# A change to a kernel

A Trainium2 kernel in Tile. Each change is traced through the code before it is run; then its result is given, and at the end why.

## The inputs

From the reference program:

~~~python
D_MODEL = 1024
BATCH = 1
SEQ = 512
DEPTH = 1
CHUNK = 64
Q_BLOCK = 128
EPS = 1e-6
D_MIX = D_MODEL
M_HEADS = 4
M_WIDTH = D_MIX // 2
M_HEAD_DIM = M_WIDTH // M_HEADS
CONV_WIDTH = 4
A_HEADS = 4
A_WIDTH = D_MIX - M_WIDTH
A_HEAD_DIM = A_WIDTH // A_HEADS
A_QK_DIM = A_HEAD_DIM // 2
IN_SIZES = (2 * M_WIDTH, M_WIDTH, M_WIDTH, M_HEADS, M_HEADS, A_WIDTH, A_WIDTH, A_WIDTH)
IN_COLS = sum(IN_SIZES)
IN_SPLITS = tuple(int(s) for s in np.cumsum(IN_SIZES)[:-1])
N_GROUPS = 4
EXPERTS_PER_GROUP = 8
N_EXPERTS = N_GROUPS * EXPERTS_PER_GROUP
TOP_K = 2
D_EXPERT = D_MODEL // 2
MOE_BLOCK = 256
GRID_W = 64
CTX_LEN = 256
D_HYENA = 512
D_GLA = D_MODEL - D_HYENA
GLA_HEADS = 4
GLA_DK = D_GLA // 2
GLA_DV = D_GLA
GLA_HEAD_DK = GLA_DK // GLA_HEADS
GLA_HEAD_DV = GLA_DV // GLA_HEADS
GATE_RANK = 16
GATE_NORMALIZER = 16.0
GLA_CHUNK = 64
SHORT_CONV = 3
FILTER_EMB = 33
FILTER_BANDS = (FILTER_EMB - 1) // 2
FILTER_HIDDEN = 64
FAST_DECAY_PCT = 0.3
SLOW_DECAY_PCT = 1.5
def setup_inputs(seed=0):
    out = dict(first_inputs(seed))
    for name, value in second_inputs(seed + 1).items():
        if name != "x":
            out[name + "_2"] = value
    return out
def setup_inputs(seed=0):
    import zlib
    import numpy as np
    out = dict(_drawn_inputs(seed))
    spreads = {}
    factors = {'b_igate': 64.0,
     'conv_b': 4.113,
     'm_norm_w': 3.022,
     'q_norm_w': 5.212,
     'k_norm_w': 4.299,
     'lambda_q1': 4.993,
     'a_norm_w': 3.586,
     'norm2_w': 3.468,
     'b_group': 5.609,
     'b_expert': 4.018,
     'ctx_2': 5.178,
     'c_ctx_2': 6.718,
     'norm_mlp_2': 20.085,
     'conv_b_2': 20.797,
     'gk_w_fwd_2': 3.276,
     'gk_b_fwd_2': 8.0,
     'gk_w_bwd_2': 3.329,
     'gk_b_bwd_2': 8.0,
     'gla_norm_2': 54.879,
     'norm_mix_2': 2.826,
     'filt_b1_2': 8.0,
     'filt_b2_2': 4.702,
     'filt_b3_2': 4.83,
     'filt_freq_2': 8.0}
    for name, (base, spread) in spreads.items():
        noise = np.random.default_rng([zlib.crc32(name.encode()), seed]).standard_normal(out[name].shape)
        drawn = base * np.exp(spread * noise) if base else spread * noise
        out[name] = __import__('jax').numpy.asarray(drawn.astype(out[name].dtype))
    for name, factor in factors.items():
        out[name] = (out[name] * factor).astype(out[name].dtype)
    return out
~~~

## The kernel

This version passes the check below. Parts that the changes do not touch are left out, as marked.

~~~python
import contextlib
import itertools
import math
import numpy as np
import concourse.bass as bass
import concourse.tile as tile
from concourse import mybir
from concourse.bass import ds
F32 = mybir.dt.float32
F32R = mybir.dt.float32r
BF = mybir.dt.bfloat16
I32 = mybir.dt.int32
AF = mybir.ActivationFunctionType
OP = mybir.AluOpType
# ... lines 15 to 17 left out
NST, DBL, MID, NMAX = 34, 4, 24, 15
SPEC = 13
ORDER = "uuutssgududssududu"
LAST = "uuutssuddddssuuuu"
# ... lines 22 to 31 left out
def rsqrt(g, pool, ss, n, scale, tag):
    *steps, y = rsqrt_steps(g, pool, ss, n, scale, tag)
    for f in steps:
        f()
    return y
def rsqrt_steps(g, pool, ss, n, scale, tag):
# ... lines 38 to 42 left out
    def last():
        g.last = nc.vector.scalar_tensor_tensor(y, t, 1.5, y, op0=OP.add, op1=OP.mult).ins
# ... lines 45 to 51 left out
def roots(g, v, tts):
    V = g.nc.vector
    s1, a, y, t = ([v[:, tt, i:i + 1] for tt in tts] for i in range(1, 5))
# ... lines 55 to 60 left out
    for _ in range(3):
# ... lines 62 to 65 left out
def split_psum(g, hi, lo, ps, scale=None):
# ... lines 67 to 69 left out
        nc.vector.tensor_tensor(lo, ps, hi, op=OP.subtract)
    else:
        nc.scalar.activation(hi, ps, AF.Copy, scale=scale)
        nc.vector.scalar_tensor_tensor(lo, ps, scale, hi, op0=OP.mult, op1=OP.subtract)
def ring(g, kind, shape, dt):
    if kind == "raw" and g.once and g.turn[kind] == g.once[0][0]:
        return g.once.pop(0)[1]
    pools = g.rings[kind]
    pool, tag, bufs = pools[g.turn[kind] % len(pools)]
    g.turn[kind] += 1
    if pool is not g.resid:
        return pool.tile(shape, dt, name=tag, tag=tag, bufs=bufs)
    if bufs == 0:
        g.xraw = pool.tile([128, 2, 2, 512], F32, name="xr", tag=tag, bufs=1)
    return g.xraw[:, bufs]
def xtile(g, shape, name, dt=F32R):
    g.turn_x += 1
    return g.moe.tile(shape, dt, name=name, tag=f"xg{g.turn_x % 3}", bufs=1)
def set_rings(g, extra=(), base=True):
    g.rings = {"raw": [(g.wst, "wraw", g.nraw)] * g.nraw if base else [], "hi": [(g.wst, "whi", g.nhl)], "lo": [(g.wst, "wlo", g.nhl)]}
    g.turn = dict.fromkeys(g.rings, 0)
    for pool, tag, nr, nh in extra:
        g.rings["raw"] += [(pool, tag + "r", nr)] * nr
        if nh:
            g.rings["hi"].append((pool, tag + "h", nh))
            g.rings["lo"].append((pool, tag + "l", nh))
def wload(g, w, k0, nk, c0, ncol):
    raw = ring(g, "raw", [128, 2, 512], F32)
    g.nc.sync.dma_start(raw[:, :nk, :ncol], w[k0:k0 + nk * 128, c0:c0 + ncol].rearrange("(a p) c -> p a c", p=128))
    return raw
def wchunk(g, w, k0, nk, c0, ncol, raw=None, to=None):
    nc = g.nc
    if raw is None:
        raw = wload(g, w, k0, nk, c0, ncol)
# ... lines 104 to 111 left out
    g.nc.tensor.matmul(ps, ah, bh, start=start, stop=False)
    g.nc.tensor.matmul(ps, al, bh, start=False, stop=False)
    g.nc.tensor.matmul(ps, ah, bl, start=False, stop=stop)
def dense_nat(g, xh, xl, w, c0, ncol, evac, nkt=8, kt0=0, ntt=4, tail=0, pre=None, to=None):
# ... lines 116 to 125 left out
        for tt in range(ntt):
# ... lines 127 to 129 left out
    if tail:
        last = [wchunk(g, w, (kt0 + c) * 128, 2, c0, ncol, to=to and [t[:, c - end:c - end + 2, :] for t in to])
                for c in range(end, nkt, 2)]
        for tt in range(ntt):
            for i, (hi, lo) in enumerate(last):
                part(tt, end + 2 * i, hi, lo)
            evac(tt, acc[tt][:, :ncol])
def dense_tr(g, xh, xl, w, c0, ntile, evac, nkt=8, M=128, N=512, first=False):
    acc = [g.ps.tile([128, 512], F32, name="acc", tag="acc", bufs=4) for _ in range(ntile)]
# ... lines 139 to 143 left out
    if first:
        begin = 4
        hl = [wchunk(g, w, c * 128, 2, c0, ntile * M) for c in (0, 2)]
        for n in (slice(0, N // 2), slice(N // 2, N)):
            for c in (0, 2):
                for j in range(ntile):
                    part(j, c, *hl[c // 2], n)
# ... lines 151 to 160 left out
def setup(g):
# ... lines 162 to 169 left out
    g.identf = g.const.tile([128, 128], F32, name="identf")
# ... lines 171 to 173 left out
class Rows:
    def __init__(self, g, name, n):
        self.t = [g.resid.tile([128, 2, n], F32, name=name + i, tag="x" + i, bufs=1) for i in "ab"]
    def __getitem__(self, i):
        return self.t[i[1] // 2][i[0], i[1] % 2, i[2]]
def load_x(g, src):
    g.x = Rows(g, "x", 1024)
    for tt in range(4):
        g.nc.sync.dma_start(g.x[:, tt, :], src[tt * 128:tt * 128 + 128, :])
def mixer1(g, mp):
    nc, A = g.nc, g.A
    xh = g.ahl.tile([128, 8, 512], F32R, name="xh", tag="ahi", bufs=1)
    xl = g.ahl.tile([128, 8, 512], F32R, name="xl", tag="alo", bufs=1)
    w_in = A["w_in"][0]
    def big(name, slot=None):
        return mp.tile([128, 4 * 516], F32, name=name, tag="n8" + (slot or name), bufs=1)
    xT = [big(f"xT{i}", sl)[:, :2048].rearrange("p (a b) -> p a b", a=4) for i, sl in enumerate(("av", "o"))]
    pre = []
    for c in range(0, 8, 2):
        nc.sync.dma_start(xT[c // 4][:, c % 4:c % 4 + 2, :], A["l_xT"][:, c:c + 2, :])
        pre.append(wload(g, w_in, c * 128, 2, 2056, 512))
    load_x(g, A["x"][0])
    x = g.x
    nc.sync.dma_start(g.identf, A["c_ident"])
    def front():
        for c in range(0, 8, 2):
            for kt in (c, c + 1):
                t, sc = xT[kt // 4][:, kt % 4, :], col(g, "norm1_w", kt)
                nc.scalar.activation(xh[:, kt, :], t, AF.Copy, scale=sc)
                nc.vector.scalar_tensor_tensor(xl[:, kt, :], t, sc, xh[:, kt, :], op0=OP.mult, op1=OP.subtract)
# ... lines 204 to 206 left out
    def row_scale():
        ss = mp.tile([128, 4], F32, name="ss1")
        for tt in range(4):
            scr = mp.tile([128, 1024], F32, name="scr4", tag="p", bufs=4)
            if tt % 2:
                nc.vector.scalar_tensor_tensor(scr, x[:, tt, :], 1.0, x[:, tt, :], op0=OP.mult, op1=OP.mult,
                                               accum_out=ss[:, tt:tt + 1])
            else:
                nc.scalar.activation(scr, x[:, tt, :], AF.Square, accum_out=ss[:, tt:tt + 1])
        g.r1 = rsqrt(g, mp, ss, 4, 1.0 / 1024, "r1")
    def row_scale_row(r1):
        pr = g.ps.tile([128, 512], F32, name="pr", tag="t", bufs=4)
        for tt in range(4):
            dg = mp.tile([128, 128], F32, name="dg", tag="dg", bufs=2)
            nc.vector.tensor_scalar(dg, g.identf, r1[:, tt:tt + 1], None, op0=OP.mult)
# ... lines 222 to 231 left out
    def side():
        mod_setup(g)
        yield
    side = side()
    def step():
        next(side, None)
    g.side = front()
    fill(g)
    dense_nat(g, xh, xl, w_in, 2056, 512, nat(aq), pre=pre)
    g.side = ada(g, mp, range(4), 4, "ada")
# ... lines 242 to 259 left out
    for d in range(2):
        c = slice(32 * d, 32 * d + 4)
        nc.vector.tensor_copy(ghi[:, :, c], graw[:, :, d, :])
        nc.vector.tensor_tensor(glo[:, :, c], graw[:, :, d, :], ghi[:, :, c], op=OP.subtract)
    pg = g.ps.tile([128, 512], F32, name="pg", tag="t", bufs=4)
    for kt in range(8):
        mm3(g, pg[:36, :], ghi[:, kt, :], glo[:, kt, :], xh[:, kt, :], xl[:, kt, :], kt == 0, kt == 7)
    step()
    dense_nat(g, xh, xl, w_in, 3080, 512, nat(av))
    step()
    gates = mlstm_gates(g, mp, pg, gb, rb)
    o = big("o")[:, :2048].rearrange("p (a b) -> p a b", a=4)
    step()
# ... lines 273 to 282 stand in the diff
        nc.gpsimd.memset(dst[:, :, 0:4], 0.0)
        def f(j, ps):
            ch = base + j
            u = dst[:, j, :]
            nc.vector.tensor_tensor(u[:, 4:516], ps, rb, op=OP.mult)
            cv = mp.tile([128, 512], F32, name="cv", tag="cv", bufs=2)
            nc.scalar.activation(cv, u[:, 1:513], AF.Identity, scale=col(g, "conv_w", ch), bias=col(g, "conv_b", ch))
            for k in range(1, 4):
                nc.vector.scalar_tensor_tensor(cv, u[:, k + 1:k + 513], col(g, "conv_w", k * 8 + ch), cv, op0=OP.mult, op1=OP.add)
            th = mp.tile([128, 512], F32, name="th", tag="cu", bufs=2)
            nc.scalar.activation(th, cv, AF.Tanh, scale=0.5)
            nc.vector.scalar_tensor_tensor(u[:, 4:516], th, 1.0, cv, op0=OP.add, op1=OP.mult)
        return f
# ... lines 296 to 303 left out
    def evo(tt, ps):
        nr = g.r1h
        nc.scalar.activation(mo[:, tt, :], ps, AF.Tanh, scale=nr[:, tt:tt + 1])
# ... lines 307 to 311 left out
    yh = g.ahl.tile([128, 8, 512], F32R, name="yh", tag="ahi", bufs=1)
    yl = g.ahl.tile([128, 8, 512], F32R, name="yl", tag="alo", bufs=1)
    for src, kt0, nm in ((o, 4, "a_norm_w"), (hm, 0, "m_norm_w")):
        if nm == "a_norm_w":
            sc = mp.tile([128, 1], F32, name="anw")
            nc.vector.tensor_scalar(sc, col(g, nm), 1.0 - LAMBDA_INIT, None, op0=OP.mult)
        else:
            sc = col(g, nm)
        for h in range(4):
            pt = g.ps.tile([128, 512], F32, name="pt", tag="acc" if kt0 else "t", bufs=4)
            for tt in range(4):
                nc.tensor.transpose(pt[:, tt * 128:tt * 128 + 128], src[:, tt, h * 128:h * 128 + 128], g.identf)
            split_psum(g, yh[:, kt0 + h, :], yl[:, kt0 + h, :], pt, sc)
# ... lines 325 to 328 left out
def add_w_out(g, yh, yl, kt0):
    nc = g.nc
    w_out = g.A["w_out"][0]
    for dh in range(2):
        def add(tt, ps, dh=dh):
            xs = g.x[:, tt, dh * 512:dh * 512 + 512]
            nc.vector.tensor_tensor(xs, ps, xs, op=OP.add)
            if kt0 == 0 and dh == 1:
                nc.gpsimd.dma_start(g.xs[tt * 128:tt * 128 + 128, :], g.x[:, tt, :])
        dense_nat(g, yh, yl, w_out, dh * 512, 512, add, nkt=4, kt0=kt0, tail=2 * (kt0 == 0 and dh == 1))
def group_rms(g, mp, src, n, D, scale, tag, big):
    nc = g.nc
    sq = big("sq")[:, :2048].rearrange("p (a b) -> p a b", a=4)
    nc.scalar.activation(sq, src, AF.Square)
    ss = mp.tile([128, n], F32, name=tag + "s", tag=tag + "s")
    nc.vector.tensor_reduce(ss, sq.rearrange("p a (b c) -> p (a b) c", c=D), axis=AX.X, op=OP.add)
    r = rsqrt(g, mp, ss, n, scale, tag)
    v = src.rearrange("p a (b c) -> p (a b) c", c=D)
    nc.vector.tensor_tensor(v, v, r[:, :, None].to_broadcast([128, n, D]), op=OP.mult)
def attention(g, mp, aq, ak, av, o, big):
    nc, A = g.nc, g.A
    lv = mp.tile([128, 4, 64], F32, name="lv", tag="graw", bufs=1)
    nc.scalar.dma_start(lv.rearrange("p a b -> p (a b)"), A["l_lambda"].to_broadcast([128, 256]))
    ld = mp.tile([128, 4], F32, name="ld")
    for i in range(2):
        nc.vector.scalar_tensor_tensor(lv[:, 2 * i, :], lv[:, 2 * i, :], 1.0, lv[:, 2 * i + 1, :], op0=OP.mult,
                                       op1=OP.mult, accum_out=ld[:, i:i + 1])
# ... lines 356 to 367 left out
    qz = big("qz", "sq")[:, :2048].rearrange("p (i c t) -> p i c t", i=2, c=2)
    nc.gpsimd.memset(qz, 0.0)
    for h in range(4):
        hs = slice(h * 128, h * 128 + 128)
        pq = g.ps.tile([128, 512], F32, name="pq", tag="t", bufs=4)
        for tt in range(4):
            nc.tensor.transpose(pq[:, tt * 128:tt * 128 + 128], aq[:, tt, hs], g.identf)
# ... lines 375 to 379 left out
        for tt in range(4):
            nc.tensor.transpose(pk[:, tt * 128:tt * 128 + 128], ak[:, tt, hs], g.identf)
        kT = mp.tile([128, 512], F32, name="kT", tag="kT", bufs=2)
        nc.vector.tensor_scalar(kT, pk, col(g, "k_norm_w"), None, op0=OP.mult)
        for qt in range(4):
# ... lines 385 to 387 left out
            for c in range(2):
# ... lines 389 to 392 left out
                nc.scalar.activation(p[:, c, :n], s[:, :n], AF.Exp, bias=st[:, c:c + 1], accum_out=st[:, 2 + c:3 + c])
# ... lines 394 to 398 left out
            for kb in range(qt + 1):
                nc.tensor.transpose(pa[:, kb * 128:kb * 128 + 128], p[:, 0, kb * 128:kb * 128 + 128], g.identf)
            at = mp.tile([128, 512], F32, name="at", tag="at", bufs=2)
# ... lines 402 to 407 left out
def mlstm_gates(g, mp, pg, gb, rb):
# ... lines 409 to 417 left out
    nc.scalar.activation(sp, sp, AF.Exp, scale=-1.0)
# ... lines 419 to 421 left out
    one = g.ones[0:4, 0:1].to_broadcast([4, 512])
    nc.vector.tensor_tensor_scan(B, one, lf, 0.0, op0=OP.mult, op1=OP.add)
    nc.vector.tensor_tensor(ig, ig, B, op=OP.subtract)
    M = lf
# ... lines 426 to 432 left out
    for tt in range(4):
# ... lines 434 to 441 left out
def mlstm(g, mp, gates, mq, mk, v1, mo, hm, big):
    nc, A = g.nc, g.A
    ac, em, Mh, Ml = gates
    for h in range(4):
# ... lines 446 to 452 left out
        for s in range(4):
            t0 = s * 128
# ... lines 455 to 461 left out
        for tt in range(4):
# ... lines 463 to 475 left out
def routing_setup(g):
# ... lines 477 to 487 left out
    g.iota = p.tile([128, 256], F32, name="iota")
    nc.gpsimd.iota(g.iota, pattern=[[1, 256]], base=0, channel_multiplier=0, allow_small_or_imprecise_dtypes=True)
    g.jm = g.gap.tile([128, 8], F32, name="jm")
    nc.vector.tensor_scalar(g.jm, g.iota[:, 0:8], -16.0, None, op0=OP.add)
    g.before = g.gap.tile([128, 128], BF, name="before")
# ... lines 493 to 495 left out
def routing_rows(g):
    nc, x, tp = g.nc, g.x, g.gap
    ss = tp.tile([128, 4], F32, name="ss2")
# ... lines 499 to 501 left out
    hl = g.ahl.tile([128, 4, 1024], F32R, name="hl", tag="alo", bufs=1)
    for tt in range(4):
# ... lines 504 to 512 left out
    for tt in range(4):
        if tt == 3:
            scales(3, 1)
        for i in range(2):
            pt = g.ps.tile([128, 512], F32, name="pt", tag="t", bufs=4)
# ... lines 518 to 528 left out
    for t in range(4):
        if t == 3:
            h.append(g.gap1.tile([128, 1024], F32, name="h", tag="y", bufs=2))
# ... lines 532 to 535 left out
    for t0, n in ((0, 3), (3, 1)):
        nc.vector.tensor_tensor(lg[:, t0:t0 + n], pl[t0 // 3][:, t0 * 36:(t0 + n) * 36].rearrange("p (a b) -> p a b", b=36),
                                r2[:, t0:t0 + n, None].to_broadcast([128, n, 36]), op=OP.mult)
    g.hh, g.hl, g.lg = hh, hl, lg
def routing(g, first):
    nc, tp, p, lg = g.nc, g.gap, g.moe, g.lg
    nc.vector.tensor_tensor(lg, lg, g.bge[:, None, :].to_broadcast([128, 4, 36]), op=OP.add)
    def new(shape, name, dt=F32):
        return tp.tile(shape, dt, name=name)
# ... lines 545 to 548 left out
    V = nc.vector
    gl = lg[:, :, 0:4]
    gm = new([128, 4], "gm")
    V.tensor_reduce(gm, gl, axis=AX.X, op=OP.max)
    gd = new([128, 4, 4], "gd")
    V.tensor_tensor(gd, gl, bc(gm, 4), op=OP.subtract)
    gc = new([128, 4, 4], "gc")
    V.scalar_tensor_tensor(gc, gd, 0.0, jm(4), op0=OP.is_equal, op1=OP.mult)
    gi = new([128, 4], "gi")
    V.tensor_reduce(gi, gc, axis=AX.X, op=OP.min)
    go = new([128, 4, 4], "go")
    V.tensor_tensor(go, jm(4), bc(gi, 4), op=OP.is_equal)
# ... lines 561 to 565 left out
    V.tensor_reduce(m1, ei, axis=AX.X, op=OP.max)
    V.tensor_tensor(ei, ei, bc(m1, 8), op=OP.subtract)
    c8 = new([128, 4, 8], "c8")
    V.scalar_tensor_tensor(c8, ei, 0.0, jm(8), op0=OP.is_equal, op1=OP.mult)
# ... lines 570 to 575 left out
    V.tensor_reduce(m2, ei, axis=AX.X, op=OP.max)
    V.tensor_tensor(ei, ei, bc(m2, 8), op=OP.subtract)
    V.scalar_tensor_tensor(c8, ei, 0.0, jm(8), op0=OP.is_equal, op1=OP.mult)
# ... lines 579 to 582 left out
    V.scalar_tensor_tensor(v1, ik, 64.0, v1, op0=OP.mult, op1=OP.add)
# ... lines 584 to 590 left out
    for tt in range(4):
# ... lines 592 to 594 left out
    for tt in range(4):
        nc.tensor.matmul(pc[:, 128:160], g.ones_b, both[:, tt, :], start=tt == 0, stop=tt == 3)
    t0 = tp.tile([128, 2, 128], F32, name="t0", tag="t0", bufs=1)
# ... lines 598 to 602 left out
    V.tensor_scalar(g.slot0, rk, 63.5, 8192.0, op0=OP.is_ge, op1=OP.mult)
    V.tensor_tensor(v1, v1, rk, op=OP.add)
    V.tensor_tensor(g.slot0, g.slot0, v1, op=OP.add)
# ... lines 606 to 612 left out
    V.scalar_tensor_tensor(d, cm, 2.5, d, op0=OP.is_le, op1=OP.mult)
    V.tensor_scalar(cm, cm, 2.0, None, op0=OP.min)
    V.tensor_tensor(rank, g.iota[:, 0:32], cm, op=OP.subtract)
    V.tensor_scalar(pos, rank, MID - 0.5, cm[:, 31:32], op0=OP.is_ge, op1=OP.mult)
    V.tensor_tensor(pos, pos, rank, op=OP.add)
    V.scalar_tensor_tensor(rank, cm, MID - 1.0, pos, op0=OP.add, op1=OP.subtract)
    V.tensor_tensor(rank, rank, d, op=OP.mult)
    V.tensor_tensor(pos, pos, rank, op=OP.add)
    sc = new([128, 2, 32], "sc")
    V.tensor_scalar(rank, pos, -float(MID), 0.0, op0=OP.add, op1=OP.max)
    V.tensor_scalar(rank, rank, 2.0, 64.0, op0=OP.min, op1=OP.mult)
# ... lines 624 to 629 left out
    V.tensor_reduce(vc, t1, axis=AX.X, op=OP.add)
# ... lines 631 to 636 left out
    V.tensor_tensor(le, pos[0:1, None, :].to_broadcast([1, 32, 32]), g.iota[0:1, 0:32, None].to_broadcast([1, 32, 32]), op=OP.is_equal)
    nc.gpsimd.tensor_tensor(le, le, g.iota[0:1, None, 0:32].to_broadcast([1, 32, 32]), op=OP.mult)
    eo = new([1, 64], "eo")
    V.tensor_reduce(eo[:, 32:64], le, axis=AX.X, op=OP.add)
    g.eoi = p.tile([1, 64], I32, name="eoi")
    V.tensor_copy(g.eoi[:, 32:64], eo[:, 32:64])
# ... lines 643 to 649 left out
    V.tensor_scalar(ov[:, 2], ov[:, 2], 64.0, 64.0 * NST, op0=OP.mult, op1=OP.add)
    V.tensor_tensor(ov[:, 2], ov[:, 2], sc[:, 0], op=OP.subtract)
    V.tensor_tensor(ov[:, 2], ov[:, 2], sc[:, 1], op=OP.subtract)
    t1 = t1[:, 0]
    v2 = new([128, 8], "v2")
    V.tensor_tensor(t1, oh8, ov[:, 2][:, None, :].to_broadcast([128, 8, 32]), op=OP.mult)
    V.tensor_reduce(v2, t1, axis=AX.X, op=OP.add)
    V.tensor_tensor(v2, v2, vc[:, 1], op=OP.mult)
    g.slot = p.tile([128, 2, 4], F32, name="slot")
    V.tensor_tensor(g.slot.rearrange("p k a -> p (k a)"), vc[:, 0], v2, op=OP.add)
    le = g.yg.tile([1, 16, 32], F32, name="le", tag="G", bufs=1)
    V.tensor_tensor(le, ov[0:1, 1][:, None, :].to_broadcast([1, 16, 32]), g.iota[0:1, 0:16, None].to_broadcast([1, 16, 32]), op=OP.is_le)
# ... lines 662 to 664 left out
    V.tensor_copy(g.eoi[:, 0:17], eo[:, 0:17])
    wt = tp.tile([128, 28], F32, name="wt", tag="t0", bufs=1)
    gx, gs, e2, t2 = wt[:, 0:16].rearrange("p (a b) -> p a b", a=4), wt[:, 16:20], wt[:, 20:24], wt[:, 24:28]
    nc.scalar.activation(gx, gd, AF.Exp)
    nc.scalar.activation(e2, m2, AF.Exp)
    V.tensor_reduce(gs, gx, axis=AX.X, op=OP.add)
    V.reciprocal(gs, gs)
    g.wk = g.b2c.tile([128, 2, 4], F32, name="wk")
    V.tensor_scalar(t2, e2, 1.0, None, op0=OP.add)
    V.reciprocal(t2, t2)
    V.tensor_tensor(g.wk[:, 0], gs, t2, op=OP.mult)
    V.tensor_tensor(g.wk[:, 1], g.wk[:, 0], e2, op=OP.mult)
def onehots(g, pool, sl, n, G):
    nc = g.nc
    bufs = 1
    if G is None:
        G = g.yg.tile([128, 4, 256], F32R, name="G", tag="G", bufs=1)
    else:
        bufs = 2
    a = []
    for tt in range(5):
        if tt < 4:
            a.append(pool.tile([128, 256], F32, name="Ga", tag="t0" if bufs == 2 and tt % 2 else "Ga", bufs=1))
            nc.vector.tensor_scalar(a[tt][:, :n], g.iota[:, :n], sl[:, 0, tt:tt + 1], None, op0=OP.is_equal)
        if tt >= bufs - 1 and (k := tt + 1 - bufs) < 4:
            nc.vector.scalar_tensor_tensor(G[:, k, :n], g.iota[:, :n], sl[:, 1, k:k + 1], a[k][:, :n], op0=OP.is_equal, op1=OP.add)
    return G
def gather(g, pool, slot, b0, nblk, xg, G=None):
    nc = g.nc
    n = nblk * 64
    sl = pool.tile([128, 2, 4], F32, name="sl", tag="sl", bufs=2)
    nc.vector.tensor_scalar(sl, slot, float(-64 * b0), None, op0=OP.add)
    G = onehots(g, pool, sl, n, G)
    t = xtile(g, [128, 8, 256], "xg", F32)
    xg.append(t)
    yield
    for kt in range(8):
        ks = slice(kt * 128, kt * 128 + 128)
        pg = g.ps.tile([128, 512], F32, name="pgx", tag="t", bufs=4)
        for i, src in enumerate((g.hh, g.hl)):
# ... lines 705 to 708 left out
class Chunks:
    def __init__(self, g, e):
        w = g.A["l_moe"]
        self.g, self.raw = g, {}
        self.w = w[e] if isinstance(e, int) else w[ds(e, 1)].rearrange("o p a c -> (o p) a c")
    def load(self, c):
        self.raw[c] = raw = ring(self.g, "raw", [128, 2, 512], F32)
        self.g.nc.sync.dma_start(raw.rearrange("p a b -> p (a b)"), self.w[:, c, :])
    def take(self, c):
        if c not in self.raw:
            self.load(c)
        return self.raw.pop(c)
def expert_block(g, pool, x, chunks, store, keep=False):
    nc = g.nc
    n = x.shape[2]
    def pair():
        p = g.ps.tile([128, 512], F32, name="acc", tag="acc", bufs=4)
        if n == 64:
            return p[0:64, :], p[64:128, :]
        return p, g.ps.tile([128, 512], F32, name="acc", tag="acc", bufs=4)
    def products(ps, lhs, c, first, last):
        raw = chunks.take(c)
        for i in range(2):
            nc.tensor.matmul(ps[i], lhs, raw[:, i, :], start=first, stop=last)
    up, gate = pair()
    for kt in range(8):
        products((up, gate), x[:, kt, :], kt, kt == 0, kt == 7)
        if kt < 7:
            yield
    a, h = (pool.tile([128, 512], F32, name="gu", tag="gu", bufs=3)[0:n] for _ in range(2))
    nc.scalar.activation(a, gate, AF.Silu)
    nc.vector.tensor_tensor(h, up, a, op=OP.mult)
    yield
    pt = g.ps.tile([128, 512], F32, name="pth", tag="t", bufs=4)
    for f in range(4):
        nc.tensor.transpose(pt[:, f * n:f * n + n], h[:, f * 128:f * 128 + 128], g.identf[:n, :n])
    hT = pool.tile([128, 4, 128], F32, name="hT", tag="hT", bufs=2)[:, :, 0:n]
    nc.scalar.activation(hT, pt[:, :4 * n].rearrange("p (a b) -> p a b", a=4), AF.Copy)
    yield
    pd = pair()
    for f in range(4):
        products(pd, hT[:, f, :], 8 + f, f == 0, f == 3)
        if f < 3:
            yield
    y = store if keep else g.yg.tile([128, 1024], F32, name="y", tag="y", bufs=2)[0:n]
    nc.vector.tensor_copy(y[:, 0:512], pd[0])
    nc.scalar.activation(y[:, 512:1024], pd[1], AF.Copy)
    if not keep:
        nc.gpsimd.dma_start(store, y)
    yield
def moe(g, pool, xg):
    nc, A = g.nc, g.A
    eng = mybir.EngineType.SP
    groups = [(b, min(4, MID - b), False) for b in range(0, MID, 4)] + [(MID, 4, True)] + [(b, min(4, NST - b), False) for b in range(MID + 4, NST, 4)]
    def rows(i):
        xg = []
        return gather(g, pool, g.slot1, *groups[i][:2], xg), xg
    place, last, side = 0, None, iter(())
    def chunks():
        nonlocal place
        e = place
        if place >= DBL:
            e = nc.values_load(g.eoi[0:1, 32 + place:33 + place], engines=[eng], min_val=0, max_val=31)
        place += 1
        return Chunks(g, e)
    def run(order, block, ngather=0):
        nonlocal last
        for which in order:
            if which == "u":
                next(block)
            elif which == "s":
                next(side, None)
            elif which == "g":
                for _ in range(ngather):
                    next(steps, None)
# ... lines 784 to 789 stand in the diff
            if i == 7:
                context_norm(g, pool)
            next(steps, None)
            for b in range(0, nb, 2 if double else 1):
                ch = chunks()
                r0, n = (b0 + b) * 64, 128 if double else 64
                block = expert_block(g, pool, xg[0][:, :, b * 64:b * 64 + n], ch, g.Y[r0:r0 + n, :])
                if place == SPEC:
# ... lines 798 to 822 stand in the diff
        for _ in last:
# ... lines 824 to 906 stand in the diff
TWO_PI_LO = 2.0 * math.pi - 6.28125
def mod_setup(g):
    nc, p = g.nc, g.b2c
    cc = col(g, "c", n=16)
    g.sc2 = p.tile([128, 16], F32, name="sc2")
    nc.scalar.activation(g.sc2, cc, AF.Tanh, scale=0.5)
    nc.vector.scalar_tensor_tensor(g.sc2, g.sc2, 1.0, cc, op0=OP.add, op1=OP.mult)
    nc.vector.tensor_scalar(g.sc2, g.sc2, 0.5, None, op0=OP.mult)
    g.mod = p.tile([128, 64], F32, name="mod")
def ada(g, pool, cbs, nctx, tag, ptag="acc"):
    nc, A = g.nc, g.A
    w = A["w_ada_2"][0]
    def end(cb, vs, acc):
# ... lines 920 to 925 left out
    last = None
    for cb in cbs:
        vs = (0, 1) if cb < nctx else (0,)
        for c in range(4):
            raw = ring(g, "raw", [128, 2, 512], F32)
            nc.sync.dma_start(raw, w[c * 256:c * 256 + 256, cb * 512:cb * 512 + 512].rearrange("(a p) c -> p a c", p=128))
            if c == 0:
                if last:
                    end(*last)
                acc = [pool.tile([128, 512], F32, name="adac", tag=f"{tag}{v}", bufs=1) for v in vs]
            for k in range(2):
                kt = c * 2 + k
                for v in vs[::-1]:
                    s = g.sc2[:, v * 8 + kt:v * 8 + kt + 1]
                    with g.tc.high_priority(-100):
                        if v == 1 and kt in (1, 3, 5):
                            t = acc[v] if kt == 0 else pool.tile([128, 512], F32, name="adat", tag="adat", bufs=1)
                            nc.scalar.activation(t, raw[:, k, :], AF.Copy, scale=s)
                            if kt:
                                nc.gpsimd.tensor_tensor(acc[v], acc[v], t, op=OP.add)
                        elif kt == 0:
                            nc.vector.tensor_scalar(acc[v], raw[:, k, :], s, None, op0=OP.mult)
                        else:
                            nc.vector.scalar_tensor_tensor(acc[v], raw[:, k, :], s, acc[v], op0=OP.mult, op1=OP.add)
            yield
        last = cb, vs, acc
    yield
    end(*last)
def fill(g):
    if g.side:
        next(g.side, None)
def fill_all(g):
    for _ in g.side or ():
        pass
    g.side = None
def filt_sin(g, a, n, ps, b):
    nc = g.nc
    nc.vector.tensor_scalar(a, ps, col(g, b, P=64), col(g, "filt_freq", P=64), op0=OP.add, op1=OP.mult)
# ... lines 964 to 987 left out
def spectrum(g, pool):
# ... lines 989 to 993 left out
    nc.sync.dma_start(dl, A["c_deltas"].to_broadcast([128, 512]))
# ... lines 995 to 1003 left out
    sq = g.b2d.tile([128, 512], F32, name="sqa", tag="rb", bufs=1)
# ... lines 1005 to 1011 left out
    nc.vector.tensor_copy(alt, sm[:, 6:7].to_broadcast([128, 2]))
    yield
    yield
    def place(name, dt=F32):
        return g.moe.tile([128, 2, 512], dt, name=name, tag="nr", bufs=g.nn)
    g.spec = g.tc.dram_tile([8, 128, 512], F32, name="spec")
    for d, table in enumerate(("c_fcos", "c_fsin")):
        hi, lo = (g.resid.tile([128, 4, 512], F32R, name="f" + n, tag="x" + i, bufs=1) for n, i in (("hi", "a"), ("lo", "b")))
        for i in range(2):
# ... lines 1021 to 1031 left out
            for r in range(2):
                first = not (d or i or r)
                nc.scalar.activation(sq if first else dec[:, r], eo[:, r], AF.Square)
                if not first:
                    nc.gpsimd.tensor_tensor(sq, sq, dec[:, r], op=OP.add)
# ... lines 1037 to 1047 left out
            if i == 1:
                raw = wload(g, A[table], 0, 2, 0, 512)
            yield
        thi, tlo = wchunk(g, A[table], 0, 2, 0, 512, raw, [place("ft" + n, F32R) for n in ("hi", "lo")])
# ... lines 1052 to 1085 left out
def norm_rows(g, pool, x, nt, tag, tmp):
    nc = g.nc
    ss = pool.tile([128, 2, nt], F32, name=tag + "ss", tag=tag + "ss", bufs=1)
    for tt in range(nt):
# ... lines 1090 to 1104 left out
def hidden_T(g, pool, rows, hi, lo, sc, sh):
    nc = g.nc
    n = len(rows) * 128
    for kt in range(8):
        pt = g.ps.tile([128, 512], F32, name="pt", tag="t", bufs=4)
        for tt, x in enumerate(rows):
# ... lines 1111 to 1119 left out
def hidden_T2(g, pool, row, hi, lo, sc, sh, k):
    nc = g.nc
    pt = g.ps.tile([128, 2, 256], F32, name="pt", tag="t", bufs=4)
    t = pool.tile([128, 2, 256], F32, name="hTt", tag="w2", bufs=g.nw2)
    for i in range(2):
        for tt in range(2):
# ... lines 1126 to 1152 left out
    for tt in range(nt):
# ... lines 1154 to 1157 left out
    nc.scalar.activation(e, e, AF.Exp, scale=-1.0)
# ... lines 1159 to 1165 left out
    for tt in range(2):
# ... lines 1167 to 1173 left out
def context_hidden(g, pool):
    nc = g.nc
    cc = pool.tile([128, 8], F32, name="cc", tag="cc", bufs=1)
    nc.vector.scalar_tensor_tensor(cc, g.mod[:, 56:64], 1.0, col(g, "norm_mix", n=8), op0=OP.add, op1=OP.mult)
    h = xtile(g, [128, 8, 256], "hc", F32)
    for k in range(0, 8, 2):
        pt = g.ps.tile([128, 2, 256], F32, name="pt", tag="t", bufs=4)
        for i in range(2):
            for tt in range(2):
                nc.tensor.transpose(pt[:, i, tt * 128:tt * 128 + 128], g.xc[:, tt, (k + i) * 128:(k + i) * 128 + 128], g.identf)
        for i in range(2):
            nc.scalar.activation(h[:, k + i], pt[:, i], AF.Identity, scale=cc[:, k + i:k + i + 1], bias=g.mod[:, 48 + k + i:49 + k + i])
        if k == 2:
            yield
    yield
    gr = g.b2c.tile([33, 512], F32, name="gr", tag="S0", bufs=1)
    pg = g.ps.tile([128, 512], F32, name="pgr", tag="t", bufs=4)
    for kt in range(8):
        nc.tensor.matmul(pg[:32, :256], g.wg2f[:, kt, :], h[:, kt, :], start=kt == 0, stop=kt == 7)
    nc.vector.memset(gr[32:33, :], 1.0)
    nc.scalar.activation(gr[0:32, 0:256], pg[:32, 0:256], AF.Copy)
    g.hc = h, gr
    yield
def context(g, pool):
# ... lines 1198 to 1202 left out
    for tt in range(2):
# ... lines 1204 to 1216 left out
    for out, n in ((kn, 256), (vn, 512)):
        acc = [g.ps.tile([128, 512], F32, name="acc", tag="acc", bufs=4)[:, :n] for _ in range(2)]
        for c in range(0, 8, 2):
            raw = g.pre.pop(0)
# ... lines 1221 to 1223 left out
        for tt in range(2):
            nc.scalar.activation(out[:, tt, :], acc[tt], AF.Copy)
    kw = g.yg.tile([128, 2, 4, 2, 64], F32, name="kw", tag="G", bufs=1)
    for tt in range(2):
# ... lines 1228 to 1231 left out
        for tt in range(2):
# ... lines 1233 to 1241 left out
def mixer2(g, pool):
    nc, A = g.nc, g.A
    w = A["w_in_2"][0]
    def slot(name, tag, dt=F32):
# ... lines 1246 to 1248 left out
    with g.tc.high_priority(200):
        rows = combine(g, pool)
    with g.tc.issue_after(g.last):
# ... lines 1252 to 1254 left out
        g.side = ada(g, pool, range(4, 10), 4, "adaw")
# ... lines 1256 to 1309 left out
            pt = g.ps.tile([128, 512], F32, name="pt", tag="t", bufs=4)
# ... lines 1311 to 1349 left out
        sq = slot("gsq", "8")
        nc.scalar.activation(sq, o, AF.Square)
        ss = pool.tile([128, 16], F32, name="gss")
# ... lines 1353 to 1358 left out
        yg = [slot("ygh", "2", F32R), slot("ygl", "8", F32R)]
        for h in range(4):
            pt = g.ps.tile([128, 512], F32, name="pt", tag="t", bufs=4)
# ... lines 1362 to 1389 left out
        for half in range(2):
            for c in (0, 2):
                hl = wchunk(g, w_out, (4 + c) * 128, 2, half * 512, 512)
# ... lines 1393 to 1415 left out
        for half in range(2):
            hl = [wchunk(g, w_out, c * 128, 2, half * 512, 512) for c in (0, 2)]
# ... lines 1418 to 1423 left out
        with g.tc.manual_schedule(engines={mybir.EngineType.DVE}):
            mlp_in.finish([add(1, tt) for tt in range(4)])
class MlpIn:
    def __init__(self, g, pool):
        self.g, self.pool = g, pool
        self.cc = pool.tile([128, 8], F32, name="cc3")
        g.nc.vector.scalar_tensor_tensor(self.cc, g.mod[:, 32:40], 1.0, col(g, "norm_mlp", n=8), op0=OP.add, op1=OP.mult)
        self.v = pool.tile([128, 4, 5], F32, name="hmv")
# ... lines 1432 to 1437 left out
    def pair(self, p):
        g, v = self.g, self.v
        tt = 2 * p
        roots(g, v, (tt, tt + 1))
        row = self.pool.tile([128, 2, 1024], F32, name="hmx", tag=("s1", "s12")[p], bufs=1)
# ... lines 1443 to 1459 left out
def gla(g, pool, slot, lg, qk, v):
# ... lines 1461 to 1463 left out
    nc.gpsimd.tensor_tensor(dbl, g.ones, g.identf, op=OP.add)
# ... lines 1465 to 1483 left out
    for tt in range(4):
# ... lines 1485 to 1492 left out
    for h in range(4):
        hs = slice(h * 128, h * 128 + 128)
        pq = g.ps.tile([128, 512], F32, name="pq", tag="t", bufs=4)
        for tt in range(4):
# ... lines 1497 to 1501 left out
        for tt in range(4):
# ... lines 1503 to 1521 left out
        for d in range(2):
            for c in range(4):
                for sh in range(2):
                    ss = slice(c * 128 + sh * 64, c * 128 + sh * 64 + 64)
                    t0, t1 = (0, 2) if sh == d else ((1, 2) if d == 0 else (0, 1))
                    nc.tensor.matmul(pa[d][sh * 64:sh * 64 + 64, c, t0:t1, :].rearrange("p a b -> p (a b)"),
                                     z[:, d, ss], qT[:, h, c * 128 + t0 * 64:c * 128 + t1 * 64], start=True, stop=True)
        at = pool.tile([128, 4, 128], F32, name="gat", tag="w2", bufs=g.nw2)
# ... lines 1530 to 1543 left out
def mlp(g, pool, done):
# ... lines 1545 to 1547 left out
    g.side = ada(g, pool, (10, 11), 4, "adam", "t")
    w1, w2 = A["w_mlp1_2"][0], A["w_mlp2_2"][0]
    for fh in range(2):
# ... lines 1551 to 1564 left out
        for half in range(2):
# ... lines 1566 to 1572 left out
            last = fh == 1 and half == 1
            to = [g.ahl.tile([128, 8, 512], F32R, name="wl" + n, tag="a" + n, bufs=1) for n in ("hi", "lo")] if last else None
            with g.tc.manual_schedule(engines={mybir.EngineType.DVE}) if last else contextlib.nullcontext():
                dense_nat(g, mh, ml, w2[fh * 2048:fh * 2048 + 2048, :], half * 512, 512, add, nkt=16, tail=4 * last, to=to)
def final(g, pool, out):
    nc, A = g.nc, g.A
    nf = pool.tile([128, 1024], F32, name="nf")
    nc.sync.dma_start(nf, A["norm_final_2"].rearrange("(o d) -> o d", o=1).to_broadcast([128, 1024]))
    v = pool.tile([128, 4, 5], F32, name="finv")
    h = [slice(i * 512, i * 512 + 512) for i in range(2)]
    def square(half, tt):
        scr = pool.tile([128, 512], F32, name="finq", tag="w2", bufs=g.nw2)
        nc.scalar.activation(scr, g.x[:, tt, h[half]], AF.Square, accum_out=v[:, tt, half:half + 1])
# ... lines 1586 to 1623 left out
def ktiles(w):
    return np.ascontiguousarray(w.reshape(-1, 128, w.shape[-1]).transpose(1, 0, 2))
# ... lines 1626 to 1653 left out
def host_consts():
# ... lines 1655 to 1685 left out
    for nm, fn in (("cos", np.cos), ("sin", np.sin)):
        tab = fn(ang)
        c["c_f" + nm] = tab.astype(f32)
        end = np.zeros((n, 2))
        end[:, 0] = np.tile(sgn, 4) * ((k % 2 == 0) == (nm == "cos"))
        c["c_i" + nm] = np.ascontiguousarray(np.concatenate([tab.T, end], 1).astype(f32))
# ... lines 1692 to 1695 left out
    return c
def build(tc, A, out, dbg=None, stop=None):
    g = Ctx()
    g.tc, g.nc, g.A, g.dbg = tc, tc.nc, A, dbg or {}
    nc = g.nc
    g.nraw, g.nhl, g.nm, g.nn = 5, 2, 10, 2
    g.side, g.pool_lo, g.once, g.turn_x = None, "0", [], -1
    with tc.tile_pool(name="ps", bufs=1, space=PSUM) as g.ps, tc.tile_pool(name="const", bufs=1, reuse_waits="tile") as g.const, \
            tc.tile_pool(name="resid", bufs=1, reuse_waits="tile") as g.resid, tc.tile_pool(name="wst", bufs=1, reuse_waits="tile") as g.wst, \
            tc.tile_pool(name="ahl", bufs=1, reuse_waits="tile") as g.ahl, \
            tc.tile_pool(name="b2c", bufs=1, reuse_waits="tile") as g.b2c, \
            contextlib.ExitStack() as stack:
        set_rings(g)
# ... lines 1709 to 1715 stand in the diff
            gaps = [tc.tile_pool(name=n, bufs=1, side=d, reuse_waits="tile") for n, d in (("gap", "right"), ("gap1", "left"))]
            g.gap, g.gap1 = [p.__enter__() for p in gaps]
            setup2(g)
            routing_setup(g)
            add_w_out(g, yh, yl, 0)
            routing_rows(g)
            gaps[1].__exit__(None, None, None)
            with tc.tile_pool(name="yg", bufs=1, reuse_waits="tile") as g.yg:
                t = g.moe.tile([128, 2, 2, 512], F32, name="x2r", tag="xg2", bufs=1)
                g.once += [(14, t[:, i]) for i in range(2)]
                g.once += [(14, g.yg.tile([128, 2, 512], F32, name="yr", tag="y", bufs=2)) for _ in range(2)]
                xg = []
                routing(g, lambda: [0 for _ in gather(g, g.gap, g.slot0, 0, DBL, xg, G=g.G0)])
                gaps[0].__exit__(None, None, None)
                set_rings(g, [(g.moe, "m", g.nm, 0), (g.moe, "n", g.nn, 0)])
                g.rings["raw"] += [(g.wst, n, g.nhl) for n in ("whi", "wlo")] * g.nhl
                g.rings["raw"] += [(g.resid, "x" + i, j) for i in "ab" for j in range(2)]
                with tc.tile_pool(name="mblk", bufs=1, reuse_waits="tile") as mb:
                    moe(g, mb, xg)
            set_rings(g)
        block2(g, out)
def kernel(**inputs):
# ... lines 1738 to 1742 left out
    for name, a in {**{n: inputs[n] for n in WHOLE}, **laid(inputs), **host_consts()}.items():
        a = np.ascontiguousarray(a)
        arrays[f"in_{name}"] = a
        args[name] = nc.dram_tensor(f"in_{name}", a.shape, mybir.dt.from_np(a.dtype), kind="ExternalInput").ap()
# ... lines 1747 to 1751 left out
~~~

## The check

Each version is built for the chip and then run in the instruction-level simulator with its race detector on. The run must end, and the outputs must be finite and agree with the reference within bounds. A version can fail by a data race, a semaphore race, a deadlock, NaN or inf, wrong values, a read of memory that it has not written, or a refusal by the build. The simulator fills memory that was never written with NaN and refuses most reads of bytes that still belong to an earlier tile. Tile gives a tile its slot at its first write; tiles of one tag take their slots in the order in which the code first writes them, while other ready work may be reordered; a deadlock over slots is found when the kernel is built.

## Change 1, to the kernel above

~~~diff
--- before.py
+++ after.py
@@ -273,10 +273,6 @@
     attention(g, mp, aq, ak, av, o, big)
     load_x(g, A["x"][0])
     x = g.x
-    zz = mp.tile([64, 1024], F32, name="zz", tag="p", bufs=4)
-    nc.gpsimd.memset(zz, 0.0)
-    nc.sync.dma_start(g.Y[64 * NST - 128:64 * (NST + NMAX), :].rearrange("(b p) c -> p b c", p=64),
-                      zz[:, None, :].to_broadcast([64, NMAX + 2, 1024]))
     mq4, mk4 = (big(n)[:, :2064].rearrange("p (a b) -> p a b", a=4) for n in ("mq", "mk"))
     mq, mk = mq4[:, :, 4:516], mk4[:, :, 4:516]
     def conv(base, dst):
@@ -784,6 +780,7 @@
             elif last:
                 next(last)
         last = block
+    nmore = nc.values_load(g.eoi[0:1, 16:17], min_val=0, max_val=NMAX)
     with g.tc.manual_schedule(engines={mybir.EngineType.PE}):
         for i, (b0, nb, double) in enumerate(groups[:-1]):
             steps, nxt = rows(i + 1)
@@ -798,25 +795,15 @@
                     g.rings["raw"] = [r for r in g.rings["raw"] if r[0] is not g.resid and r[1] != "nr"]
                     side = spectrum(g, pool)
                 run(ORDER, block, 8 * (2 if double else 1) // nb)
-                before = ch
             xg = nxt
         for _ in side:
             pass
-    load_x(g, g.xs)
-    first = chunks()
-    for c in LAST.replace("t", "").replace("s", ""):
-        if c == "u":
-            first.load(len(first.raw))
-        else:
-            before.load(8 + len(before.raw))
-    more_blocks(g, pool)
-    spare = [g.moe.tile([128, 2, 512], F32, name="spare", tag="nr", bufs=g.nn) for _ in range(2)]
-    keep = spare[0].rearrange("p a b -> p (a b)")
-    b0 = groups[-1][0]
-    side = itertools.chain(last_slots(g, pool, b0, spare[1]), context_hidden(g, pool))
-    with g.tc.manual_schedule(engines={mybir.EngineType.PE}):
+        load_x(g, g.xs)
+        spare = [g.moe.tile([128, 2, 512], F32, name="spare", tag="nr", bufs=g.nn) for _ in range(2)]
+        keep = spare[0].rearrange("p a b -> p (a b)")
+        side = itertools.chain(last_slots(g, pool, groups[-1][0], spare[1]), context_hidden(g, pool))
         for b in range(2):
-            block = expert_block(g, pool, xg[0][:, :, b * 64:b * 64 + 64], chunks() if b else first, keep[b * 64:b * 64 + 64], keep=True)
+            block = expert_block(g, pool, xg[0][:, :, b * 64:b * 64 + 64], chunks(), keep[b * 64:b * 64 + 64], keep=True)
             run(LAST, block)
             if b == 0:
                 gathered(g)
@@ -824,83 +811,103 @@
             pass
         for _ in side:
             pass
-    last_rows(g, keep)
+    more_blocks(g, pool, nmore)
+    add_rows(g, keep, g.wl)
+    squares(g)
     context_load(g)
     context(g, pool)
-def more_blocks(g, pool):
-    nc = g.nc
-    kept = g.rings, g.turn, g.turn_x
-    set_rings(g, [(g.moe, "n", g.nn, 0)], base=False)
-    n = nc.values_load(g.eoi[0:1, 16:17], min_val=0, max_val=NMAX)
-    slt = pool.tile([128, 2, 4], F32, name="slt", tag="slt", bufs=1)
-    nc.vector.tensor_scalar(slt, g.slot, float(-64 * NST), None, op0=OP.add)
+def more_blocks(g, pool, n):
+    nc, V = g.nc, g.nc.vector
+    kept = g.turn_x
+    set_rings(g, [(g.moe, "m", g.nm, 0)], base=False)
+    slt = pool.tile([128, 2, 4], F32, name="slt", tag="sl", bufs=2)
+    V.tensor_scalar(slt, g.slot, float(-64 * NST), None, op0=OP.add)
     with g.tc.For_i(0, n) as i:
         xg = []
         for _ in gather(g, pool, slt, 0, 1, xg):
             pass
         e = nc.values_load(g.eoi[0:1, ds(i, 1)], engines=[mybir.EngineType.SP], min_val=0, max_val=31)
-        for _ in expert_block(g, pool, xg[0][:, :, 0:64], Chunks(g, e), g.Y[ds(i * 64 + 64 * NST, 64), :]):
+        y = g.yg.tile([128, 1024], F32, name="y", tag="y", bufs=2)[0:64]
+        for _ in expert_block(g, pool, xg[0][:, :, 0:64], Chunks(g, e), y, keep=True):
             pass
-        nc.vector.tensor_scalar(slt, slt, -64.0, None, op0=OP.add)
-    g.rings, g.turn, g.turn_x = kept
+        add_rows(g, y, slot_weights(g, pool, slt, g.yg.tile([128, 2, 512], F32, name="lwt", tag="y", bufs=2), 64))
+        V.tensor_scalar(slt, slt, -64.0, None, op0=OP.add)
+    set_rings(g)
+    g.turn_x = kept
+def slot_weights(g, pool, sl, t, n):
+    V = g.nc.vector
+    w = t[:, 0, :4 * n].rearrange("p (a b) -> p a b", a=4)
+    for tt in range(4):
+        a = pool.tile([128, 256], F32, name="lw", tag="Ga", bufs=1)
+        for k in range(2):
+            V.tensor_scalar(a[:, k * n:k * n + n], g.iota[:, 0:n], sl[:, k, tt:tt + 1], g.wk[:, k, tt:tt + 1], op0=OP.is_equal, op1=OP.mult)
+        V.tensor_tensor(w[:, tt], a[:, 0:n], a[:, n:2 * n], op=OP.add)
+    pt = g.ps.tile([128, 512], F32, name="pw", tag="t", bufs=4)
+    for tt in range(4):
+        g.nc.tensor.transpose(pt[:n, tt * 128:tt * 128 + 128], w[:, tt], g.identf)
+    g.nc.scalar.activation(t[:n, 1], pt[:n], AF.Copy)
+    return t[:n, 1]
 def last_slots(g, pool, b0, spare):
     V = g.nc.vector
-    sl, a, b = (pool.tile([128, 2, 4], F32, name="ls", tag=tag, bufs=n) for tag, n in (("slt", 1), ("sl", 2), ("sl", 2)))
+    sl, a = (pool.tile([128, 2, 4], F32, name="ls", tag="sl", bufs=2) for _ in range(2))
     V.tensor_scalar(sl, g.slot, -64.0 * b0, None, op0=OP.add)
-    V.tensor_scalar(a, sl, -0.5, None, op0=OP.is_ge)
-    V.tensor_scalar(b, sl, 127.5, None, op0=OP.is_le)
-    V.tensor_tensor(a, a, b, op=OP.mult)
-    V.tensor_scalar(a, a, -1.0, 1.0, op0=OP.mult, op1=OP.add)
-    V.tensor_tensor(b, g.slot, a, op=OP.mult)
+    g.wl = slot_weights(g, pool, sl, spare, 128)
+    V.tensor_scalar(a, sl, -0.5, None, op0=OP.is_le)
+    V.tensor_tensor(sl, g.slot, a, op=OP.mult)
     g.sloti = g.b2c.tile([128, 2, 4], I32, name="sloti")
-    V.tensor_copy(g.sloti, b)
-    wt = spare[:, 0].rearrange("p (a b) -> p a b", a=4)
-    for tt in range(4):
-        t = pool.tile([128, 256], F32, name="lw", tag="Ga", bufs=1)
-        for k in range(2):
-            V.tensor_scalar(t[:, k * 128:k * 128 + 128], g.iota[:, 0:128], sl[:, k, tt:tt + 1], g.wk[:, k, tt:tt + 1], op0=OP.is_equal, op1=OP.mult)
-        V.tensor_tensor(wt[:, tt], t[:, 0:128], t[:, 128:256], op=OP.add)
-    V.tensor_tensor(g.wk, g.wk, a, op=OP.mult)
-    pt = g.ps.tile([128, 512], F32, name="pw", tag="t", bufs=4)
-    for tt in range(4):
-        g.nc.tensor.transpose(pt[:, tt * 128:tt * 128 + 128], wt[:, tt], g.identf)
-    g.wl = spare[:, 1]
-    g.nc.scalar.activation(g.wl, pt, AF.Copy)
+    V.tensor_copy(g.sloti, sl)
+    g.wy = pool.tile([128, 2, 4], F32, name="wy")
+    V.tensor_tensor(g.wy, g.wk, a, op=OP.mult)
     yield
 def gathered(g):
     nc = g.nc
-    g.yk = [g.ahl.tile([128, 2, 2, 1024], F32, name="yk", tag=tag, bufs=1) for tag in ("ahi", "alo")]
+    y = {}
     for tt in range(4):
         for k in range(2):
-            nc.gpsimd.indirect_dma_start(out=g.yk[tt // 2][:, tt % 2, k, :], out_offset=None, in_=g.Y,
+            y[tt, k] = ring(g, "raw", [128, 2, 512], F32).rearrange("p a b -> p (a b)")
+            nc.gpsimd.indirect_dma_start(out=y[tt, k], out_offset=None, in_=g.Y,
                                          in_offset=bass.IndirectOffsetOnAxis(ap=g.sloti[:, k, tt:tt + 1], axis=0))
     for tt in range(4):
         for k in range(2):
             x = g.x[:, tt, :]
-            nc.vector.scalar_tensor_tensor(x, g.yk[tt // 2][:, tt % 2, k, :], g.wk[:, k, tt:tt + 1], x, op0=OP.mult, op1=OP.add)
-def last_rows(g, y):
+            nc.vector.scalar_tensor_tensor(x, y[tt, k], g.wy[:, k, tt:tt + 1], x, op0=OP.mult, op1=OP.add)
+def add_rows(g, y, w):
     for tt in range(4):
         for h in (slice(0, 512), slice(512, 1024)):
             ps = g.ps.tile([128, 512], F32, name="pc", tag="acc" if h.start else "t", bufs=4)
-            g.nc.tensor.matmul(ps, g.wl[:, tt * 128:tt * 128 + 128], y[:, h], start=True, stop=True)
+            g.nc.tensor.matmul(ps, w[:, tt * 128:tt * 128 + 128], y[:, h], start=True, stop=True)
             x = g.x[:, tt, h]
             g.nc.vector.tensor_tensor(x, x, ps, op=OP.add)
+class Bits:
+    def __init__(self, t):
+        self.t, self.n = t, 0
+    def tile(self, shape, dt, name, tag=None):
+        self.n += shape[1]
+        return self.t[:, self.n - shape[1]:self.n]
+def squares(g):
+    t, u = (g.ahl.tile([128, 4, 1024], F32, name="sq", tag=tag, bufs=1) for tag in ("ahi", "alo"))
+    bits = Bits(u[:, 0])
+    ss = bits.tile([128, 4], F32, name="css")
+    for tt in range(4):
+        g.nc.scalar.activation(t[:, tt], g.x[:, tt, :], AF.Square, accum_out=ss[:, tt:tt + 1])
+    r = []
+    for t0, n in ((0, 3), (3, 1)):
+        y = rsqrt(g, bits, ss[:, t0:t0 + n], n, 1.0 / 1024, f"hl{n}")
+        r += [y[:, i:i + 1] for i in range(n)]
+    g.rx = r
 def combine(g, pool):
     nc = g.nc
     rows = []
-    ss = pool.tile([128, 4], F32, name="css")
+    for tag in ("3", "12", "9"):
+        pool.tile([128, 4, 512], F32, name="later", tag="s" + tag, bufs=1)
+    t = [pool.tile([128, 2, 1024], F32, name="xn", tag=tag, bufs=1) for tag in ("s1", "s2")]
     for tt in range(4):
-        nc.scalar.activation(g.yk[tt // 2][:, tt % 2, 0, :], g.x[:, tt, :], AF.Square, accum_out=ss[:, tt:tt + 1])
-    t = [pool.tile([128, 2, 1024], F32, name="xn", tag=tag, bufs=1) for tag in ("s1", "s2")]
-    for t0, n in ((0, 3), (3, 1)):
-        r = rsqrt(g, pool, ss[:, t0:t0 + n], n, 1.0 / 1024, f"hl{n}")
-        for tt in range(t0, t0 + n):
-            row, x, sc = t[tt // 2][:, tt % 2, :], g.x[:, tt, :], r[:, tt - t0:tt - t0 + 1]
-            if tt == 1:
-                nc.scalar.activation(row, x, AF.Copy, scale=sc)
-            else:
-                g.last = nc.vector.tensor_scalar(row, x, sc, None, op0=OP.mult).ins
-            rows.append(row)
+        row, x = t[tt // 2][:, tt % 2, :], g.x[:, tt, :]
+        if tt == 1:
+            nc.scalar.activation(row, x, AF.Copy, scale=g.rx[tt])
+        else:
+            g.last = nc.vector.tensor_scalar(row, x, g.rx[tt], None, op0=OP.mult).ins
+        rows.append(row)
     return rows
 MAGIC = 12582912.0
 TWO_PI_HI = 6.28125
@@ -1709,7 +1716,7 @@
         setup(g)
         with tc.tile_pool(name="mx1", bufs=1, reuse_waits="tile") as mp:
             g.xs = tc.dram_tile([512, 1024], F32, name="xs")
-            g.Y = tc.dram_tile([64 * (NST + NMAX), 1024], F32, name="ybuf")
+            g.Y = tc.dram_tile([64 * (NST - 2), 1024], F32, name="ybuf")
             yh, yl = mixer1(g, mp)
         g.b2d = stack.enter_context(tc.tile_pool(name="b2d", bufs=1, reuse_waits="tile"))
         with tc.tile_pool(name="moe", bufs=1, reuse_waits="tile") as g.moe:
~~~

### Trace

1. The diff, in order.
- mixer1: the `zz` tile (tag "p"), its memset and its DMA to the tail of `g.Y` go.
- moe: `nmore` is loaded from `g.eoi[0:1, 16:17]` before the block loop.
- moe: `load_x`, `spare`, `side` and the last two blocks join the one PE-ordered region. Preloads into `first` and `before` go, and `more_blocks` moves behind the last two blocks.
- `more_blocks`: ring "m" instead of "n", `slt` on tag "sl", results added to `g.x` instead of stored in `g.Y`.
- `slot_weights` is factored out; `last_slots` uses one threshold and writes `g.wy`.
- `gathered`: eight raw-ring tiles instead of `yk` in ahl.
- `squares` and `Bits` use ahl; `combine` reads `g.rx` and names three unwritten "later" tiles.
- `g.Y` shrinks to 64·32 = 2048 rows.

2. Is every row of the smaller `g.Y` written, and is every index inside it? With MID 24 and NST 34 the groups start at 0, 4, 8, 12, 16, 20, 24 (double), 28 and 32 (two blocks). `groups[:-1]` stores rows 0..1535 in 64s, 1536..1791 as two 128-row blocks, and 1792..2047 in 64s. The last group goes to `keep`. In `last_slots`, `sl` = slot − 2048 and `a` = (sl <= −0.5), so slots 0..2047 stay and all others become row 0, which is written. `g.wy` is `g.wk` times `a`, so those rows weigh 0. The removed zero fill began at row 64·32 = 2048, so no remaining row depended on it.

3. Is each contribution added exactly once? Slots 2048..2175 match iota 0..127 in `slot_weights(g, pool, sl, spare, 128)`. Overflow slots start at 2176 = 64·NST, and `slt` starts at slot − 2176. Trip 0 matches 0..63, then `slt` drops by 64; trip 1 matches the next 64, and the last trip behaves alike. `g.wk` is no longer masked, which the loop needs because it reads `g.wk` after `last_slots`. The three ranges are disjoint and complete.

4. Shapes in `slot_weights`. For n = 128, `t[:, 0, :512]` is 4×128 and `a` fills 256 columns. For n = 64, `w` is 4×64 and `a[:, 0:128]` is written before it is read. Each transpose takes [128, 64] to `pt[:64, 128 columns]`, four filling 512 columns of one bank, and ACT evacuates `pt[:n]`. `add_rows` then multiplies [64, 128] by `y[:, h]` [64, 512], with K = 64 on both operands and one bank out. The add has one PSUM input, which the Trainium skill's PSUM page permits for VectorE. All legal.

5. Are `sloti` and `wy` made before `gathered`? LAST has eight "u", four "s", and five letters ("t", "d") that fall to `elif last: next(last)`. A block yields eight times through SiLU and five times after. In run b = 0 the first "s" executes `last_slots` to its yield, and the five advances finish block 31 including its `dma_start(store, y)`. `gathered` is called after that run, so all Y stores precede the indirect reads in code, and Tile tracks the DRAM tile. The skill's DMA page says issue on one engine does not order two DMAs; the dependency through `g.Y` supplies the semaphore wait.

6. Can the raw ring deadlock? After SPEC the list drops resid and "nr", leaving wraw 5, "mr" 10, whi 2, wlo 2, which is 19. `gathered` takes 8. Block 0's chunks 8..11 and block 1's twelve need 16 more, so some land on gather slots and wait for the `scalar_tensor_tensor` reads. Those need Y from block 31 (earlier in PE order), `g.x` and `g.wy`. `load_x` waits for the spectrum's "xa"/"xb" tiles, whose PE work is drained by `for _ in side` beforehand. No edge returns to block 1, so the order is acyclic.

7. `spare` on tag "nr": the ring filter excludes "nr" and the spectrum is drained. `spare[1]` is written first (side), `spare[0]` later (block 0's last advance); two slots serve both. They must survive the loop, and the loop's ring is now `(g.moe, "m", g.nm, 0)`, so "nr" is untouched. Twelve chunks over ten "mr" slots reuse two after PE reads.

8. Does the loop destroy `hc`, made earlier now? `context_hidden` takes an xtile, then `more_blocks` takes the next `turn_x`, a different one of the three tags. The previous holder there is a finished gather or perhaps `xc`, whose placing is in lines left out; the printed reader of `xc` is `context_hidden`, already emitted. `g.turn_x = kept` restores the count after `hc`. `g.hh` and `g.hl` in ahl stay live, because `squares` comes after the loop.

9. Tag "sl" has two slots: `slt` stays in one through the loop and the single `sl` in `gather` takes the other. Earlier, `last_slots` used `sl` and `a`, both read out by `g.wy`'s multiply. Tag "y" has two: block output and `lwt` in each trip, both dead after `add_rows`. PSUM uses "acc" and "t" with four buffers each, unchanged. `wy` replaces `slt` in mb at the same size.

10. `nmore`: `g.eoi[:, 0:17]` is written by `V.tensor_copy` in `routing`, before `moe`. The register lives across the blocks; each expert number loaded from `g.eoi` is a separate SP value, and the register limit is not printed. Nothing contradicts it.

11. After the loop `set_rings(g)` leaves five wraw slots, while `context` pops eight raws from `g.pre`. If they come from `context_load` (left out), loads 6..8 wait for matmuls on loads 1..3, whose operand `h` exists already; no matmul printed waits on a later load. It would only serialise.

12. `squares`: [128, 4, 1024] F32 is 16 KiB, equal to the ahl tiles. `ss` columns are written by `accum_out` before `rsqrt` reads them. `Bits.tile` accepts shape, dt, name, tag; the calls in `rsqrt_steps` are left out, so a `bufs` keyword there would be refused. `g.rx` stays valid until `combine`'s reads release the "alo" tile. The "later" tiles are neither read nor written, so they take no slot.

13. Weighing: no fault follows from the printed lines. What remains is `Bits` against the unseen `rsqrt_steps`, the long-lived register and the base ring in `context_load`. The riskiest new access is the indirect read of the shrunk `g.Y`, closed by `V.tensor_scalar(a, sl, -0.5, None, op0=OP.is_le)` with the multiply into `sl`. The forecast is a pass.

Verdict before the run: it passes the check (chance of passing: 78 in 100).

### Result

The version passed the check.

## Why change 1 passed

A near version deadlocked:

~~~text
DeadlockException: Deadlock detected!
Tile yk_6417 (needed by I-6421, InstDMACopy from kernel.py::867) is waiting for a slot of tag 'ahi' of pool 'ahl' (bufs=1); all of that tag's slots are held by hh_2620.
Tile yk_6418 (needed by I-6433, InstDMACopy from kernel.py::867) is waiting for a slot of tag 'alo' of pool 'ahl' (bufs=1); all of that tag's slots are held by hl_2621.
Tile wraw_6843 (needed by I-6844, InstDMACopy from kernel.py::98) is waiting for a slot of tag 'wraw' (without tag= or offset=, a tile's tag is its name) of pool 'wst' (bufs=5); all of that tag's slots are held by wraw_6833, wraw_6835, wraw_6837, wraw_6839, wraw_6841.
[cut]
~~~

From that version to this one:

~~~diff
--- before.py
+++ after.py
@@ -862,13 +862,14 @@
 def gathered(g):
     nc = g.nc
-    g.yk = [g.ahl.tile([128, 2, 2, 1024], F32, name="yk", tag=tag, bufs=1) for tag in ("ahi", "alo")]
+    y = {}
     for tt in range(4):
         for k in range(2):
-            nc.gpsimd.indirect_dma_start(out=g.yk[tt // 2][:, tt % 2, k, :], out_offset=None, in_=g.Y,
+            y[tt, k] = ring(g, "raw", [128, 2, 512], F32).rearrange("p a b -> p (a b)")
+            nc.gpsimd.indirect_dma_start(out=y[tt, k], out_offset=None, in_=g.Y,
                                          in_offset=bass.IndirectOffsetOnAxis(ap=g.sloti[:, k, tt:tt + 1], axis=0))
     for tt in range(4):
         for k in range(2):
             x = g.x[:, tt, :]
-            nc.vector.scalar_tensor_tensor(x, g.yk[tt // 2][:, tt % 2, k, :], g.wy[:, k, tt:tt + 1], x, op0=OP.mult, op1=OP.add)
+            nc.vector.scalar_tensor_tensor(x, y[tt, k], g.wy[:, k, tt:tt + 1], x, op0=OP.mult, op1=OP.add)
 def add_rows(g, y, w):
     for tt in range(4):
@@ -885,8 +886,9 @@
         return self.t[:, self.n - shape[1]:self.n]
 def squares(g):
-    bits = Bits(g.yk[0][:, 0, 1, :])
+    t, u = (g.ahl.tile([128, 4, 1024], F32, name="sq", tag=tag, bufs=1) for tag in ("ahi", "alo"))
+    bits = Bits(u[:, 0])
     ss = bits.tile([128, 4], F32, name="css")
     for tt in range(4):
-        g.nc.scalar.activation(g.yk[tt // 2][:, tt % 2, 0, :], g.x[:, tt, :], AF.Square, accum_out=ss[:, tt:tt + 1])
+        g.nc.scalar.activation(t[:, tt], g.x[:, tt, :], AF.Square, accum_out=ss[:, tt:tt + 1])
     r = []
     for t0, n in ((0, 3), (3, 1)):
~~~

The easiest place to break is slot lifetime in `ahl`. `more_blocks` now follows `gathered`, and the loop's `gather` still reads `for i, src in enumerate((g.hh, g.hl))`, so those tiles keep "ahi" and "alo" (bufs=1) until the loop ends.

The near version's `gathered` took `yk` from those two tags before the loop. Its message names exactly that: `yk_6417` waits for 'ahi' held by `hh_2620`, `yk_6418` for 'alo' held by `hl_2621`. The holders' last reads come in the loop, later in the code than the DMA that needs the slot, and in every trip the loop's `add_rows` adds to `g.x` behind `gathered`, which adds `yk` to it, so neither can proceed. The `wraw_6843` line is likely a consequence, since its five holders wait for work that cannot start.

This version gathers into `ring(g, "raw", [128, 2, 512], F32)`, and takes "ahi" and "alo" only in `squares`, which follows `more_blocks(g, pool, nmore)`. The ring then holds 19 slots, and the eight gather tiles are freed by reads that need nothing from block 1.

In the kernel before the change, `more_blocks(g, pool)` ran ahead of `gathered`, so `hh` and `hl` had already had their last reader. The deciding rule, one holder per slot until its last reader, comes from the message and the code. The near build gave no program, so nothing of it reached a chip.

The trace in hindsight. The forecast was right. Step 8 decided it: "`g.hh` and `g.hl` in ahl stay live, because `squares` comes after the loop". Step 6 covered the other half, recounting correctly to 5 + 10 + 2 + 2 ring slots per its tags and 8 plus 16 tiles asked of them. Step 8's remark on `xc`, step 11 on `context_load` and step 12 on `rsqrt_steps` rested on left-out lines. The result settles in the simulator those doubts and the register of step 10. The chip was not run.

To carry over. When a loop that reads long-lived tiles is moved later, check every single-buffer tag those tiles hold for a new tile first written before the loop's reads; if the loop also depends on work that needs the new tile, as here through `g.x`, such a tile can never get its slot.
